# A change to a kernel

A Trainium2 kernel in raw Bass. Each change is traced through the code before it is run; then its result is given, and at the end why.

## The inputs

From the reference program:

~~~python
D_MODEL = 1024
BATCH = 1
SEQ = 256
DEPTH = 2
MEM_LEN = 256
ROPE_THETA = 500000.0
ROPE_FRAC = 4
LN_EPS = 1e-5
NEG_INF = -1e30
DEEPNORM_ALPHA = (2 * DEPTH) ** 0.25
DEEPNORM_BETA = (8 * DEPTH) ** -0.25
A_HEADS = 4
A_QK_DIM = D_MODEL // 32
A_V_DIM = 2 * A_QK_DIM
A_QBLK = 128
B_HEADS = 6
B_HEAD_DIM = D_MODEL // 16
B_GROUPS = ((128, 1), (512, 4), (2048, 16))
C_HEADS = 4
C_K_DIM = 3 * D_MODEL // 64
C_V_DIM = 3 * D_MODEL // 32
C_GATE_RANK = 16
C_GATE_TAU = 16.0
C_CHUNK = 16
IN_SPLITS = (
    A_HEADS * 2 * A_QK_DIM, A_HEADS * 2 * A_QK_DIM, A_HEADS * A_V_DIM,
    B_HEADS * B_HEAD_DIM, B_HEADS * B_HEAD_DIM, B_HEADS * B_HEAD_DIM,
    C_HEADS * C_K_DIM, C_HEADS * C_K_DIM, C_HEADS * C_V_DIM, C_HEADS * C_V_DIM,
    C_GATE_RANK,
)
IN_BOUNDS = tuple(int(c) for c in np.cumsum((0,) + IN_SPLITS))
IN_COLS = IN_BOUNDS[-1]
VALUE_SLOTS = (2, 5, 8)
XA_HEADS = 4
XA_HEAD_DIM = D_MODEL // XA_HEADS
N_EXPERTS = 8
TOP_K = 2
F_MOE = 7 * D_MODEL // 2
~~~

The reference program's inputs, by name, type and shape:

~~~text
x: float32 [1, 256, 1024]
mem: float32 [1, 256, 1024]
positions: int32 [1, 256]
w_in: float32 [2, 1024, 3088]
lam_q1: float32 [2, 32]
lam_k1: float32 [2, 32]
lam_q2: float32 [2, 32]
lam_k2: float32 [2, 32]
diff_norm_g: float32 [2, 64]
gla_wa2: float32 [2, 16, 192]
gla_ba: float32 [2, 192]
gla_norm_g: float32 [2, 96]
w_out: float32 [2, 1024, 1024]
ln_mix_g: float32 [2, 1024]
ln_mix_b: float32 [2, 1024]
xa_wq: float32 [2, 1024, 1024]
xa_wkv: float32 [2, 1024, 2048]
xa_wo: float32 [2, 1024, 1024]
ln_xa_g: float32 [2, 1024]
ln_xa_b: float32 [2, 1024]
ffd_w13: float32 [1, 1024, 5632]
ffd_w2: float32 [1, 2816, 1024]
moe_router: float32 [1, 1024, 8]
moe_w13: float32 [1, 8, 1024, 7168]
moe_w2: float32 [1, 8, 3584, 1024]
ln_ffn_g: float32 [2, 1024]
ln_ffn_b: float32 [2, 1024]
~~~

## The kernel

This version passes the check below. Parts that the changes do not touch are left out, as marked.

~~~python
import math
from contextlib import ExitStack
import numpy as np
import concourse.bass as bass
from concourse import mybir
F32 = mybir.dt.float32
I32 = mybir.dt.int32
F32R = mybir.dt.float32r
ALU = mybir.AluOpType
ACT = mybir.ActivationFunctionType
AX = mybir.AxisListType.X
P = 128
D = 1024
S = 256
T = S // P
KC = D // P
N = 512
DEPTH = 2
# ... lines 19 to 22 left out
AH, AQ, AV = 4, 32, 64
BH, BD = 6, 64
CH, CK, CV, CR = 4, 48, 96, 16
TAU = 16.0
XH, XD = 4, 256
A_Q, A_K, A_VAL = 0, 256, 512
B_Q, B_K, B_VAL = 768, 1152, 1536
C_Q, C_K, C_VAL, C_G, C_RANK = 1920, 2112, 2304, 2688, 3072
IN_COLS = 3088
F_DENSE = 2816
NE, F_MOE = 8, 3584
# ... lines 34 to 40 left out
IN_P, KV_P, OUT_P, Q_P, O_P = 6, 4, 2, 2, 2
# ... lines 42 to 49 left out
HALF_AT = {name: i for i, name in enumerate(DENSE_HALVES)}
# ... lines 51 to 56 left out
def high_homes():
    homes = {}
    turn = 0
    for l, n, g in SPLIT_HALVES:
# ... lines 61 to 71 left out
        else:
            stage = (n - IN_P - KV_P) // 2
            at = 2 * ((n - IN_P - KV_P) % 2) + g
# ... lines 75 to 83 left out
UNITS = 7
# ... lines 85 to 89 left out
LEVELS = 7
# ... lines 91 to 93 left out
def shape_constants():
# ... lines 95 to 103 left out
    level = np.zeros((P, LEVELS, P // 2), np.int32)
    for v in range(LEVELS):
        half = (P // 2) >> v
# ... lines 107 to 118 left out
def bass_decoder(nc, a, out):
    ctx = ExitStack()
    with ctx:
        def sb(name, shape, dt=F32):
            return ctx.enter_context(nc.sbuf_tensor(name, shape, dt))
        def sem(name):
            return ctx.enter_context(nc.semaphore(name))
# ... lines 126 to 132 left out
        ident, before, ones, place = (square[:, n, :] for n in range(4))
# ... lines 134 to 191 left out
        o_tok = late[:, 8192:10240].rearrange("p (t d) -> p t d", t=T)
        dec = late[:, 10240:14336].rearrange("p (v n) -> p v n", v=8)
# ... lines 194 to 202 left out
        memT = sb("memT", [P, KC, S])
        centred = memT[:, 0:D // S, :].rearrange("p c s -> p (c s)")
        h = sb("h", [P, T, IN_COLS])
        hflat = h[:, :, :].rearrange("p t n -> p (t n)")
        h_hi = h_r[:, :, :].rearrange("p t n -> p (t n)")[:, 0:F_DENSE // P * S].rearrange("p (c s) -> p c s", s=S)
        h_lo = late_r[:, 2048:2048 + F_DENSE // P * S].rearrange("p (c s) -> p c s", s=S)
        q_tok = h[:, :, 0:D]
        o_xa = h[:, :, D:2 * D]
# ... lines 211 to 217 stand in the diff
                "dec_early": late_r[:, 10240:12288], "keys": late_r[:, 4096:6144], "v_mem": late_r[:, 6144:8192],
                "probs": late_r[:, 14336:16384], "xT": xT_r[:, :, :].rearrange("p c s -> p (c s)")}
        high_split = {"h_qk": h_r[:, :, A_Q:B_VAL].rearrange("p t (s n) -> p s t n", s=2)[:, :, :, 0:N],
                      "h_gate": h_r[:, :, 2 * D:3 * D].rearrange("p t (s n) -> p s t n", s=2)}
        pT = qk[:, 0, :, :].rearrange("p n s -> p (n s)").rearrange("p (c s) -> p c s", c=8)
        memT_lo = sb("memT_lo", [P, KC, S], F32R)[:, :, :]
        mask_a = sb("mask_a", [P, T, S])
        mask_b = sb("mask_b", [P, T, S])
        level = sb("level", [P, LEVELS, P // 2], I32)
        lamv = sb("lamv", [P, DEPTH, 4, AQ])
        g_a = sb("g_a", [P, DEPTH, AV])
        g_c = sb("g_c", [P, DEPTH, CV])
# ... lines 230 to 243 left out
        oa_sq = decay_sum[:, :, :, :].rearrange("p b t s -> p (b t s)").rearrange("p (t n) -> p t n", t=T)
        lamp = sb("lamp", [P, 2, AQ])
        lams = sb("lams", [P, 4])
# ... lines 247 to 249 left out
        ps = ctx.enter_context(nc.psum_tensor("ps", [P, 8, N], F32))
# ... lines 251 to 261 left out
        acc_taken = [sem(f"acc_taken{b}") for b in range(4)]
        tp_ready = [sem(f"tp_ready{b}") for b in range(4)]
# ... lines 264 to 270 stand in the diff
        z_psum, z_abs, z_ln = sem("z_psum"), sem("z_abs"), sem("z_ln")
        angles, trig_ready = sem("angles"), sem("trig_ready")
# ... lines 273 to 278 left out
        gate_silu = sem("gate_silu")
        scores_ready, score_taken = sem("scores_ready"), sem("score_taken")
        max_ready, probs_ready, diff_ready = sem("max_ready"), sem("probs_ready"), sem("diff_ready")
        turn_ready, turn_taken, pv_done = sem("turn_ready"), sem("turn_taken"), sem("pv_done")
# ... lines 283 to 291 stand in the diff
        xo_ready, xo_taken = sem("xo_ready"), sem("xo_taken")
        var_ready, rstd_ready = sem("var_ready"), sem("rstd_ready")
# ... lines 294 to 318 left out
        vstep = sem("vstep")
        sstep = sem("sstep")
# ... lines 321 to 327 stand in the diff
                TURN[name, l] = 2 + 6 * l + n
        def acc_use(l, n):
            return l * L1_ACC + (n if n < IN_P else n - KV_P)
        def w_panel(l, n):
            def cols(w, c0, width=N):
                return w.rearrange("(c p) n -> p c n", p=P)[:, :, c0:c0 + width]
            for w, count in ((a["w_in"][l], IN_P), (a["xa_wkv"][l], KV_P), (a["w_out"][l], OUT_P),
# ... lines 335 to 344 left out
        def dense_src(l, n, g):
            src = w_panel(l, n)
# ... lines 347 to 365 left out
        def piece_bank(i):
            return (1, 1, 5, 7, 5, 2, 3, 1)[i]
        def piece_out(i):
            n, t = divmod(i, 2)
            if n < 2:
                return kT[:, 2 * i:2 * i + 2, :].rearrange("p c s -> p (c s)")
            return v_mem[:, t, (n - 2) * N:(n - 1) * N]
# ... lines 373 to 379 left out
        def wait_used(engine, index):
# ... lines 381 to 386 left out
            elif IN_P <= n < IN_P + KV_P:
                engine.wait_ge(kv_psum, 2 * KV_P * l + 2 * (n - IN_P) + 2)
# ... lines 389 to 396 stand in the diff
        @block.sync
        def _(sp):
# ... lines 399 to 401 left out
            sp.dma_start(ident, a["square"][:, 0, :]).then_inc(x_in, 16)
# ... lines 403 to 407 left out
            def load_constants():
# ... lines 409 to 420 left out
                ):
                    sp.dma_start(dst, src).then_inc(const_in, 16)
# ... lines 423 to 425 left out
            def load_ln(k):
# ... lines 427 to 430 left out
                for n, w in enumerate((g, b)):
                    sp.dma_start(ln_gb[:, n, :], a[w][l:l + 1, :].to_broadcast([P, D])).then_inc(ln_in, 16)
            def dense(l, n):
                for g in range(1 if n == L1 - 1 else 2):
                    at = HALF_AT[l, n, g]
                    if at == 0:
                        continue
                    if at >= DENSE_SLOTS:
                        wait_used(sp, at - DENSE_SLOTS)
                    sp.dma_start(raw_half(l, n, g), dense_src(l, n, g)).then_inc(dense_in[at % DENSE_SLOTS], 16)
# ... lines 441 to 460 left out
            def item_half(q, i, e):
                if q < 4 * MOE_PAIRS:
                    c0 = (q // 2 % 2) * F_MOE + q // 4 * N
                    r = 4 * (q % 2)
                    src = a["moe_w13"][0, e].rearrange("(c p) n -> p c n", p=P)[:, r:r + 4, c0:c0 + N]
                else:
                    r = 2 * (q - 4 * MOE_PAIRS)
                    src = a["moe_w2"][0, e].rearrange("(c p) n -> p c n", p=P)[:, r:r + 2, :]
                slot = ring[:, RAW_ORDER[q % RAW_SLOTS], :].rearrange("p (c n) -> p c n", c=4 if q < 4 * MOE_PAIRS else 2)
                sp.dma_start(slot, src).then_inc(raw_in[q % RAW_SLOTS], 16)
# ... lines 471 to 489 left out
            with sp.If(n_items > NE):
                with sp.Fori(NE, n_items) as i:
                    e = sp.value_load(table_i[0:1, bass.ds(i - (NE - 1), 1)], min_val=0, max_val=NE - 1)
                    item_halves(i, e)
            for m, (t, at) in enumerate(((0, slice(0, D)), (1, slice(0, N)), (1, slice(N, D)))):
                sp.wait_ge(ln_done, T * 5 + m + 1)
                sp.dma_start(out[0].rearrange("(t p) d -> p t d", p=P)[:, t, at], acc[:, t, at]).then_inc(out_done, 16)
            sp.wait_ge(out_done, 16 * 3)
        @block.gpsimd
        def _(pool):
            pool.memset(above[:, 0, :, :, :], 1.0).then_inc(warm_set, 1)
# ... lines 501 to 522 stand in the diff
                    power(POWERS * l + 3 + n, slice(n % T, n % T + 1))
        @block.scalar
        def _(act):
            step = [0]
            def done(ins):
                step[0] += 1
                ins.then_inc(sstep, 1)
                act.wait_ge(sstep, step[0])
            def take(l, n, t, dst, signal):
# ... lines 532 to 534 left out
                act.copy(dst, ps[:, b, :]).then_inc(signal, 1)
                act.wait_ge(signal, signal_count[signal.name] + 1)
                signal_count[signal.name] += 1
                act.sem_inc(acc_taken[b], 1)
# ... lines 539 to 552 left out
            def split_high(count):
                for _ in range(count):
                    k = dense_splits[0]
                    name = SPLIT_HALVES[k]
                    at = HALF_AT[name]
                    act.wait_ge(dense_in[at % DENSE_SLOTS], 16 * (at // DENSE_SLOTS + 1))
                    if HIGH_BEFORE[name]:
                        wait_used(act, HALF_AT[HIGH_BEFORE[name]])
                    act.copy(high_half(*name), as_high(raw_half(*name), *name)).then_inc(dense_hi, 1)
                    dense_splits[0] += 1
            def take_piece(l, i):
                act.wait_ge(kv_psum, 2 * KV_P * l + i + 1)
                act.copy(piece_out(i), ps[:, piece_bank(i), :]).then_inc(kv_act, 1)
# ... lines 566 to 568 left out
            )):
                act.dma_start(dst, src, allow_slow_non_contiguous=(n == 0)).then_inc(pos_in, 16)
            def first_high():
                act.wait_ge(first_in, 16)
                act.copy(high_half(*SPLIT_HALVES[0])[:, 0:2, :], raw_half(*SPLIT_HALVES[0])[:, 0:2, :]).then_inc(first_hi, 1)
            def rest_high():
                act.wait_ge(dense_in[0], 16)
                act.copy(high_half(*SPLIT_HALVES[0])[:, 2:4, :], raw_half(*SPLIT_HALVES[0])[:, 2:4, :]).then_inc(dense_hi, 1)
# ... lines 577 to 581 left out
            def high(q, i, first=False):
# ... lines 583 to 585 left out
                act.copy(w_hi[:, q % SPLIT_SLOTS, :], ring[:, RAW_ORDER[q % RAW_SLOTS], :]).then_inc(hi_ready, 1)
# ... lines 587 to 590 left out
            for l in range(DEPTH):
                for n in range(IN_P):
# ... lines 593 to 606 left out
                    if n == 1:
                        act.wait_ge(rank_in, 16 * (l + 1))
                        act.copy(wr_hi, w_rank[:, l, :, :]).then_inc(wr_high, 1)
                    if n == 2:
                        act.wait_ge(rankT_psum, l + 1)
                        act.copy(rankT, ps[0:CR, 4, 0:S]).then_inc(rankT_sb, 1)
                        act.wait_ge(lam_dots, l + 1)
                        act.activation(lams[:, 0:2], lams[:, 0:2], ACT.Exp).then_inc(lam_exps, 1)
# ... lines 615 to 619 left out
                    if n == 4:
                        split_high(1)
                        act.wait_ge(decT_psum, l + 1)
                        act.copy(tr[:, 14:16, :], ps[:, 6, :].rearrange("p (b s) -> p b s", b=2)).then_inc(decT_sb, 1)
# ... lines 624 to 630 left out
                        act.copy(cpad[:, :, CH:2 * CH, 0:CK],
                                 h[:, :, C_K:C_VAL].rearrange("p t (h k) -> p t h k", h=CH)).then_inc(cqk_ready, 1)
# ... lines 633 to 640 left out
                def exps(u):
                    act.wait_ge(max_ready, UNITS * l + u + 1)
                    for i in range(4):
                        w = P * ((u if u < 4 else i) % 2 + 1)
                        ins = act.activation(s4[:, u % 2, i, 0:w], s4[:, u % 2, i, 0:w], ACT.Exp,
                                             bias=nmax[:, u % 2, i:i + 1], accum_out=sums[:, 4 * u + i:4 * u + i + 1])
                    ins.then_inc(probs_ready, 1)
# ... lines 648 to 653 stand in the diff
                    c0, c1 = (0, 2) if u < 4 and u % 2 == 0 else (2, 6) if u < 4 else (0, 6)
                    if c0 == 0:
                        ins = act.copy(pT[:, 0:2, :], ps[:, 2, 0:2 * P].rearrange("p (c s) -> p c s", c=2))
                        if c1 > 2:
                            done(ins)
# ... lines 659 to 669 stand in the diff
                split_high(1)
                take_piece(l, 5)
# ... lines 672 to 674 left out
                take_piece(l, 6)
                act.wait_ge(level_scores, GSTEPS * (l + 1))
                for hp in range(2):
                    act.copy(stx[:, :, hp, :], ps[:, 4 + 2 * hp, 0:S].rearrange("p (b s) -> p b s", b=2))\
                        .then_inc(cross_taken, 1)
                for t in range(T):
                    act.wait_ge(gla_out, T * l + t + 1)
                    act.activation(gla_sq[:, t, :], ps[:, 2 + t, 0:CH * CV], ACT.Square).then_inc(gla_square, 1)
# ... lines 683 to 689 left out
                def cross_exps(t):
                    act.wait_ge(xmax_ready, T * l + t + 1)
                    for i in range(XH):
                        ins = act.activation(s4[:, t, i, :], cross_bank(t, i), ACT.Exp, bias=nmax[:, t, i:i + 1],
                                             scale=XD ** -0.5, accum_out=sums[:, 4 * t + i:4 * t + i + 1])
# ... lines 695 to 733 left out
                if l == 0:
                    for n in range(FFN_CHUNKS + 1):
                        if n < FFN_CHUNKS:
                            w = min(N, F_DENSE - n * N)
                            for t in range(T):
# ... lines 739 to 744 left out
                                act.sem_inc(acc_taken[t], 1)
# ... lines 746 to 761 left out
            def misc(j, i, dst, groups, signal):
# ... lines 763 to 765 left out
                act.copy(dst, ps[:, 6 + b, 0:groups * P].rearrange("p (c s) -> p c s", c=groups)).then_inc(signal, 1)
# ... lines 767 to 770 left out
            act.sem_inc(g_taken, 1)
            def take_y(i):
                for n in range(2):
# ... lines 774 to 777 left out
                    act.copy(y_hi[:, n * N:(n + 1) * N], ps[:, 4 + n, :]).then_inc(y_high, 1)
            def item(i, first=False):
                for q in range(SPLIT_SLOTS if first else 0, ITEM_HALVES):
                    high(q, i)
                    if first and q == 5:
                        act.wait_ge(gate_diff, 1)
                        act.activation(rmx[:, 2, :], rmx[:, 2, :], ACT.Exp).then_inc(gate_exp, 1)
# ... lines 785 to 813 left out
        def _(dve):
            step = [0]
            def done(ins):
                step[0] += 1
                ins.then_inc(vstep, 1)
                dve.wait_ge(vstep, step[0])
            signal_count = {h_dve.name: 0, q_dve.name: 0}
            def take(l, n, t, dst, signal):
# ... lines 822 to 827 left out
                dve.sem_inc(acc_taken[b], 1)
# ... lines 829 to 834 left out
            def norm_of(columns, width):
                done(dve.tensor_scalar(var[:, columns], var[:, columns], 1.0 / width, EPS, ALU.mult, ALU.add))
                dve.sem_inc(var_ready, 1)
            def layer_norm(k, xx, t, of_squares=None, parts=1):
# ... lines 839 to 844 left out
                dve.sem_inc(var_ready, 1)
# ... lines 846 to 849 left out
                for m in range(parts):
                    at = slice(m * D // parts, (m + 1) * D // parts)
                    done(dve.scalar_tensor_tensor(xx[:, at], xx[:, at], rstd[:, t:t + 1], ln_gb[:, 1, at], ALU.mult, ALU.add))
                    dve.sem_inc(ln_done, 1)
            def residual(l, n0, n, t):
# ... lines 855 to 859 left out
                dve.sem_inc(acc_taken[b], 1)
                done(dve.bn_stats(stats[:, t, n, :], xs))
            x_turns, dense_splits = [0], [0]
            def turn_split(m, tiles=range(T), low_into=None, high=x_hi, low=x_lo):
                for t in tiles:
                    for g in range(2):
                        x_turns[0] += 1
                        at = (slice(None), slice(4 * g, 4 * g + 4), slice(t * P, (t + 1) * P))
                        dve.wait_ge(x_split, x_turns[0])
                        into = low[at] if low_into is None else low_into[t][:, 4 * g:4 * g + 4, :]
                        dve.tensor_tensor(into, ps[:, 4 + 2 * t + g, :].rearrange("p (c s) -> p c s", c=4),
                                          high[at].bitcast(F32), ALU.subtract).then_inc(tp_taken[2 * t + g], 1)
            def split_low(count):
                for _ in range(count):
                    k = dense_splits[0]
                    name = SPLIT_HALVES[k]
                    dve.wait_ge(dense_hi, k + 1)
# ... lines 877 to 885 stand in the diff
                                  w_hi[:, q % SPLIT_SLOTS, :].bitcast(F32), ALU.subtract).then_inc(lo_ready, 1)
# ... lines 887 to 891 left out
            first_low(slice(0, 2))
            dve.wait_ge(dense_hi, 1)
            first_low(slice(2, 4)).then_inc(dense_lo, 1)
# ... lines 895 to 910 left out
            dve.sem_inc(angles, 1)
# ... lines 912 to 925 left out
            def level_exponents(v):
                half = (P // 2) >> v
                sums_v = decay_sum[:, :, :, :].rearrange("p a t s -> p (a t s)").rearrange("p (n w) -> p n w", w=2 * half)
                into = dec[:, v, :].rearrange("p (n w) -> p n w", w=2 * half)
# ... lines 930 to 937 left out
            for l in range(DEPTH):
                lam_init = 0.8 - 0.6 * math.exp(-0.3 * l)
                for n in range(IN_P):
# ... lines 941 to 958 left out
                    if n == 1:
# ... lines 960 to 962 left out
                        dve.sem_inc(lam_dots, 1)
                        done(dve.tensor_scalar(g_a[:, l, :], g_a[:, l, :], 1.0 - lam_init, None, ALU.mult))
                    if n == 2:
# ... lines 966 to 969 left out
                        dve.sem_inc(rope_done, 1)
                    if n == 3:
# ... lines 972 to 976 left out
                        dve.sem_inc(z_abs, 1)
# ... lines 978 to 1003 left out
                def masked_max(u):
                    U = UNITS * l + u
                    dve.wait_ge(scores_ready, U + 1)
# ... lines 1007 to 1017 left out
                    dve.sem_inc(score_taken, 1)
# ... lines 1019 to 1026 left out
                    dve.sem_inc(max_ready, 1)
                def difference(u):
# ... lines 1029 to 1039 stand in the diff
                                                       rs[:, 2 * j:2 * j + 1], s4[:, u % 2, 2 * j + 1, 0:w],
                                                       ALU.mult, ALU.add)
                    ins.then_inc(diff_ready, 1)
                masked_max(0)
                oa = o_tok[:, :, 0:S].rearrange("p t (h k) -> p t h k", h=AH)
                for u in range(UNITS):
                    if u + 1 < UNITS:
# ... lines 1047 to 1050 left out
                        split_low(1)
                    if u == 2:
# ... lines 1053 to 1073 stand in the diff
                        split_low(1)
                        dve.wait_ge(rstd_ready, POWERS * l + 1)
                    if u == 6:
                        rb = rstd[:, :].rearrange("p (t h) -> p t h", t=T).unsqueeze(3).to_broadcast([P, T, AH, AV])
                        done(dve.tensor_tensor(oa, oa, rb, ALU.mult))
                        gb = g_a[:, l, :].unsqueeze(1).to_broadcast([P, AH, AV])
                        for t in range(T):
                            dve.tensor_tensor(oa[:, t], oa[:, t], gb, ALU.mult)
                def dilated_output():
                    done(dve.reciprocal(rsum[:, 16:28], sums[:, 16:28]))
                    for t in range(T):
                        rv = rsum[:, 16 + t:28:2].unsqueeze(2).to_broadcast([P, BH, BD])
                        done(dve.tensor_tensor(o_tok[:, t, S:S + BH * BD].rearrange("p (h k) -> p h k", h=BH),
                                               ps[:, 1 - t, 0:BH * BD].rearrange("p (h k) -> p h k", h=BH), rv, ALU.mult))
                dve.wait_ge(dec_exp, l + 1)
                qk_all = tr[:, 10:14, :].rearrange("p b s -> p (b s)")
                def products(s):
                    half = P if s > LEVELS else P >> s
# ... lines 1092 to 1110 stand in the diff
                    dve.wait_ge(level_scores, GSTEPS * l + s + 1)
# ... lines 1112 to 1125 stand in the diff
                split_low(1)
                dve.wait_ge(pv_done, UNITS * (l + 1))
                dilated_output()
                dve.sem_inc(dilated_taken, 1)
                for s in range(LEVELS + 1):
                    if s + 2 < GSTEPS:
                        products(s + 2)
                    combine(s)
# ... lines 1134 to 1139 stand in the diff
                    norm_of(slice(4 * t, 4 * t + 4), CV)
                for t in range(T):
                    dve.wait_ge(rstd_ready, POWERS * l + t + 2)
                    oc = o_tok[:, t, S + BH * BD:D].rearrange("p (h k) -> p h k", h=CH)
# ... lines 1144 to 1150 stand in the diff
                split_low(1)
                turn_split(TURN["mix", l], (1,))
                split_low(2)
                out_p = IN_P + KV_P
# ... lines 1155 to 1168 left out
                def cross_max(t):
# ... lines 1170 to 1173 left out
                    dve.sem_inc(xmax_ready, 1)
                def cross_output(t):
# ... lines 1176 to 1184 left out
                    dve.sem_inc(xo_taken, 1)
# ... lines 1186 to 1213 left out
                else:
                    pairs = [P, NE, NE]
                    def centre(t):
                        done(dve.bn_aggr(mv[:, t, :], stats[:, t, :, :]))
                        done(dve.tensor_scalar(var[:, t:t + 1], mv[:, t, 1:2], EPS, None, ALU.add))
                        dve.sem_inc(var_ready, 1)
# ... lines 1220 to 1224 left out
                    def scale(t, g):
                        at = slice(g * N, (g + 1) * N)
# ... lines 1227 to 1229 left out
                    def choose(t):
# ... lines 1231 to 1244 left out
                        dve.sem_inc(chosen_ready, 1)
# ... lines 1246 to 1256 left out
                    dve.sem_inc(ln_done, 1)
# ... lines 1258 to 1268 left out
                    dve.sem_inc(ln_done, 1)
                if l == 0:
                    for n in range(FFN_CHUNKS + 1):
                        if n < FFN_CHUNKS:
# ... lines 1273 to 1275 left out
                            for t in range(T):
# ... lines 1277 to 1284 left out
                                dve.sem_inc(acc_taken[2 + t], 1)
# ... lines 1286 to 1289 left out
                        if n >= 1:
                            m = n - 1
                            c = min(4, F_DENSE // P - 4 * m)
                            for t in range(T):
                                at = (slice(None), slice(4 * m, 4 * m + c), slice(t * P, (t + 1) * P))
                                dve.wait_ge(h_split, 2 * m + t + 1)
                                dve.tensor_tensor(h_lo[at],
                                                  ps[:, 4 + 2 * (m % 2) + t, 0:c * P].rearrange("p (c s) -> p c s", c=c),
                                                  h_hi[at].bitcast(F32), ALU.subtract).then_inc(hT_sb[t], 1)
# ... lines 1299 to 1306 left out
                    dve.sem_inc(router_scaled, 1)
# ... lines 1308 to 1328 left out
            dve.sem_inc(he_ready, 1)
            dve.sem_inc(y_split, 2)
# ... lines 1331 to 1340 left out
            def gate_logits():
# ... lines 1342 to 1346 left out
                dve.sem_inc(gate_diff, 1)
# ... lines 1348 to 1356 left out
            def extra_items(part):
# ... lines 1358 to 1375 left out
                else:
                    done(dve.tensor_scalar(table[:, 4:5], table[:, 0:1], -1.0, None, ALU.add))
                    done(dve.tensor_copy(table_i[:, :], table[:, :]))
                    dve.sem_inc(table_ready, 1)
# ... lines 1380 to 1437 left out
            dve.sem_inc(last_added, 1)
# ... lines 1439 to 1444 left out
        def _(pe):
# ... lines 1446 to 1492 left out
            def piece(l, i, chunks=range(KC)):
                n, t = divmod(i, 2)
                if chunks[0] == 0:
                    if i == 0:
                        pe.wait_ge(acc_taken[1], acc_use(l, 4) // 2 + 1)
# ... lines 1498 to 1504 stand in the diff
                    if n < 2:
                        block, c0 = divmod(step, 4)
                        parts = (2 * c0, 2 * c0 + 1)
                    else:
                        parts = (step,)
                    for k in parts:
                        g, c = divmod(k, 4)
                        if c == 0 and t == 0 and (n >= 2 or block == 0):
                            pe.wait_ge(dense_lo, SPLIT_AT[l, IN_P + n, g] + 1)
                        for m, (p, q) in enumerate(HI_LO):
                            rows_of = (memT_hi, memT_lo)[p]
                            weights = low_half(l, IN_P + n, g)[:, c, :] if q else high_chunk(l, IN_P + n, g, c)
                            first, last = k == 0 and m == 0, k == KC - 1 and m == 2
                            if n < 2:
                                ins = pe.matmul(ps[:, piece_bank(i), block * S:(block + 1) * S],
                                                weights[:, (2 * t + block) * P:(2 * t + block + 1) * P],
                                                rows_of[:, k, :], start=first, stop=last)
                            else:
                                ins = pe.matmul(ps[:, piece_bank(i), :], rows_of[:, k, t * P:(t + 1) * P], weights,
                                                start=first, stop=last)
                        if k == 3 and t == 1 and (n >= 2 or block == 1):
                            ins.then_inc(dense_used, 1)
                if chunks[-1] == KC - 1:
                    ins.then_inc(kv_psum, 1)
# ... lines 1529 to 1537 left out
            for l in range(DEPTH):
# ... lines 1539 to 1585 left out
                def turn_heads(r, bank):
                    for c in range(2):
                        blk = 2 * r + c
                        for t in range(T):
                            if blk < 4:
                                src = h[:, t, blk * P:(blk + 1) * P]
                            elif blk < 10:
                                src = h[:, t, B_Q + (blk - 4) * P:B_Q + (blk - 3) * P]
                            else:
                                src = cpad[:, t, 2 * (blk - 10):2 * (blk - 9), :].rearrange("p h k -> p (h k)")
# ... lines 1596 to 1616 left out
                def scores(u):
                    pe.wait_ge(score_taken, 4 * (UNITS * l + u)) if u or l else None
# ... lines 1619 to 1628 left out
                    ins.then_inc(scores_ready, 1)
                def turn_probs(u):
# ... lines 1631 to 1637 left out
                    for t in range(T):
                        if u < 4 and t != u % 2:
                            continue
                        for j in range(2):
                            src = s4[:, u % 2, 2 * j + (0 if u < 4 else t), :]
                            for kt in range(t + 1):
                                blk = j * (t + 1) + kt
                                ins = pe.transpose(ps[:, 2 + t, blk * P:(blk + 1) * P], src[:, kt * P:(kt + 1) * P], ident)
                    ins.then_inc(turn_ready, 1)
                def values(u):
# ... lines 1648 to 1654 stand in the diff
                        for j in range(2):
                            if u < 4:
                                hd = 2 * (u // 2) + j
                                o, v0 = ps[:, 0, t * S + AV * hd:t * S + AV * (hd + 1)], A_VAL + AV * hd
                            else:
                                hd = 2 * (u - 4) + j
                                o, v0 = ps[:, 1 - t, BD * hd:BD * (hd + 1)], B_VAL + BD * hd
# ... lines 1662 to 1664 left out
                    ins.then_inc(pv_done, 1)
# ... lines 1666 to 1669 left out
                for u in range(UNITS):
# ... lines 1671 to 1695 left out
                    elif u == 5:
                        piece(l, 3, range(7, 8))
                    else:
                        piece(l, 4, range(2, 6))
                    turn_probs(u)
                    piece(l, (0, 1, 1, 2, 3, 4, 4)[u], ((7,), (3,), (7,), (5,), (2, 3), (0, 1), (6, 7))[u])
                    values(u)
                pe.wait_ge(score_taken, 4 * UNITS * (l + 1))
                for s in range(GSTEPS):
# ... lines 1705 to 1712 stand in the diff
                        for pair in range(2):
                            for t in range(T):
                                b = 2 * pair + t
                                at = slice(t * P, (t + 1) * P)
                                for hp in range(2):
                                    r = slice(64 * hp, 64 * hp + 64)
                                    ins = pe.matmul(ps[:, 4 + 2 * hp, b * P:(b + 1) * P], tr[r, 12 + pair, at],
# ... lines 1720 to 1728 stand in the diff
                                r = slice(64 * hp, 64 * hp + 64)
                                ins = pe.matmul(ps[:, 4 + 2 * hp, pair * P:(pair + 1) * P], qk[r, s % 2, 1, pair * S:pair * S + P],
                                                qk[r, s % 2, 0, pair * P:(pair + 1) * P], start=True, stop=True)
                    ins.then_inc(level_scores, 1)
                    if s == 0:
                        piece(l, 5, range(0, 3))
                    elif s <= 3:
                        piece(l, 5, range(s + 2, s + 3))
                    elif s == 4:
                        piece(l, 5, range(6, 8))
                        piece(l, 6, range(0, 2))
# ... lines 1740 to 1767 stand in the diff
                pe.wait_ge(kv_act, KV_ACT * (l + 1))
                gemm(l, IN_P + KV_P, (1,))
                pe.wait_ge(ln_done, T * 3 * l + 1)
                turn_tile(TURN["x1", l], x, 0)
                gemm(l, IN_P + KV_P + 1, (1,))
                q_p = IN_P + KV_P + OUT_P
# ... lines 1774 to 1895 left out
                else:
# ... lines 1897 to 1912 left out
                    def rank(t):
                        pe.wait_ge(chosen_ready, t + 1)
                        at = ps[:, 5 - t, 0:NE]
# ... lines 1916 to 1981 left out
            pe.sem_inc(half_used, SPLIT_SLOTS)
# ... lines 1983 to 2006 left out
            def item(i, first=False):
                for q in range(4 * MOE_PAIRS):
# ... lines 2009 to 2017 left out
                    products(i, q, 2 * (n % 2) + g, xe_hi, xe_lo, chunks, slice(0, N)).then_inc(half_used, 1)
# ... lines 2019 to 2084 left out
~~~

## The check

Each version is built for the chip and then run in the instruction-level simulator with its race detector on. The run must end, and the outputs must be finite and agree with the reference within bounds. A version can fail by a data race, a semaphore race, a deadlock, NaN or inf, wrong values, a read of memory that it has not written, or a refusal by the build. The simulator fills memory that was never written with NaN and refuses most reads of bytes that still belong to an earlier tile.

## Change 1, to the kernel above

~~~diff
--- before.py
+++ after.py
@@ -211,7 +211,7 @@
         cpad = sb("cpad", [P, T, 3 * CH, 64])
         qk = sb("qk", [P, 2, 2, 2 * S])
         spare = ring[:, RAW_SLOTS - 1, :]
-        st = spare[:, 0:8 * P].rearrange("p (b h s) -> p b h s", b=4, h=2)
+        st = spare[:, 0:8 * P].rearrange("p (h b s) -> p h b s", b=4, h=2)
         stx = spare[:, 8 * P:12 * P].rearrange("p (b h s) -> p b h s", b=2, h=2)
         high = {"spare": ring_r[:, RAW_SLOTS - 1, :], "ring": ring_r[:, DENSE_SLOTS, :], "o_tok": late_r[:, 8192:10240], "dec_late": late_r[:, 12288:14336],
                 "qk": qk_r[:, :, :, :].rearrange("p m n s -> p (m n s)"), "tr": late_r[:, 2048:4096],
@@ -264,7 +264,7 @@
         tp_taken = [sem(f"tp_taken{b}") for b in range(4)]
         h_act, h_dve = sem("h_act"), sem("h_dve")
         kv_psum = sem("kv_psum")
-        kv_act, kv_dve = sem("kv_act"), sem("kv_dve")
+        kv_act = sem("kv_act")
         q_act, q_dve = sem("q_act"), sem("q_dve")
         wr_high, wr_ready = sem("wr_high"), sem("wr_ready")
         rankT_psum, rankT_sb = sem("rankT_psum"), sem("rankT_sb")
@@ -283,9 +283,9 @@
         oa_taken, dilated_taken = sem("oa_taken"), sem("dilated_taken")
         dec_diff, dec_exp = sem("dec_diff"), sem("dec_exp")
         level_ready, level_scores, level_taken = sem("level_ready"), sem("level_scores"), sem("level_taken")
-        zeros_ready, cross_taken = sem("zeros_ready"), sem("cross_taken")
+        cross_taken = sem("cross_taken")
         gla_out, gla_square = sem("gla_out"), sem("gla_square")
-        gate_scaled = sem("gate_scaled")
+        oa_squared = sem("oa_squared")
         mixed = sem("mixed")
         xs_ready, xmax_ready, xp_ready = sem("xs_ready"), sem("xmax_ready"), sem("xp_ready")
         xturn_ready, xturn_taken = sem("xturn_ready"), sem("xturn_taken")
@@ -321,7 +321,7 @@
         pstep = sem("pstep")
         CONSTS = 13
         POWERS = 3 + 3 * T
-        KV_ACT, KV_DVE = 6, 2
+        KV_ACT = 8
         TURN = {"x0": 0, "mem": 1}
         for l in range(DEPTH):
             for n, name in enumerate(("mix", "x1", "q", "xa", "x2", "x3")):
@@ -389,8 +389,8 @@
             else:
                 u = acc_use(l, n)
                 engine.wait_ge(acc_ready[2 * (u % 2) + 1], u // 2 + 1)
-        def level_bank(s):
-            return 5 if s % 2 else 7
+        def level_bank(s, hp):
+            return (5 if s % 2 else 4) + 2 * hp
         def cross_bank(t, i):
             return ps[:, 4 + 2 * t + i // 2, i % 2 * S:(i % 2 + 1) * S]
         block = ctx.enter_context(nc.Block())
@@ -501,22 +501,11 @@
             pool.memset(mhalf[:, :], -0.5).then_inc(pstep, 1)
             pool.memset(cpad[:, :, :, CK:64], 0.0).then_inc(pstep, 1)
             pool.wait_ge(pstep, 2)
-            def clear(parity):
-                pool.memset(qk[:, parity, :, :], 0.0).then_inc(zeros_ready, 1)
             def power(k, c):
                 pool.wait_ge(var_ready, k + 1)
                 pool.tensor_tensor(rstd[:, c], var[:, c], mhalf[:, c], ALU.pow).then_inc(rstd_ready, 1)
             for l in range(DEPTH):
-                pool.wait_ge(scores_ready, UNITS * l + 1)
-                clear(1)
                 power(POWERS * l, slice(0, 8))
-                pool.wait_ge(pv_done, UNITS * (l + 1))
-                clear(0)
-                pool.wait_ge(gate_silu, l + 1)
-                for t in range(T):
-                    gate = h[:, t, C_G:C_RANK].rearrange("p (h k) -> p h k", h=CH)
-                    pool.tensor_tensor(gate, gate, g_c[:, l, :].unsqueeze(1).to_broadcast([P, CH, CV]), ALU.mult)\
-                        .then_inc(gate_scaled, 1)
                 for t in range(T):
                     power(POWERS * l + 1 + t, slice(4 * t, 4 * t + 4))
                 for n in range(3 * T):
@@ -648,6 +637,9 @@
                 exps(0)
                 split_high(1)
                 for u in range(UNITS):
+                    if u == 4:
+                        act.wait_ge(pv_done, UNITS * l + 4)
+                        act.copy(o_tok[:, :, 0:S], ps[:, 0, :].rearrange("p (t n) -> p t n", t=T)).then_inc(oa_taken, 1)
                     if u + 1 < UNITS:
                         exps(u + 1)
                     act.wait_ge(turn_ready, UNITS * l + u + 1)
@@ -659,11 +651,15 @@
                     if c1 == 6:
                         ins = act.copy(pT[:, 2:6, :], ps[:, 3, :].rearrange("p (c s) -> p c s", c=4))
                     ins.then_inc(turn_taken, 1)
-                    if u in (0, 4, 6):
-                        take_piece(l, (0, None, None, None, 2, None, 4)[u])
+                    for i in ((0,), (), (), (1,), (2,), (3,), (4,))[u]:
+                        take_piece(l, i)
+                    if u == 4:
+                        act.wait_ge(dec_diff, l + 1)
+                        act.wait_ge(oa_taken, l + 1)
+                        act.activation(oa_sq, o_tok[:, :, 0:S], ACT.Square).then_inc(oa_squared, 1)
+                        act.activation(dec[:, 0:4, :], dec[:, 0:4, :], ACT.Exp, scale=-1.0)
                     if u == 5:
-                        act.wait_ge(dec_diff, l + 1)
-                        act.activation(dec, dec, ACT.Exp, scale=-1.0).then_inc(dec_exp, 1)
+                        act.activation(dec[:, 4:8, :], dec[:, 4:8, :], ACT.Exp, scale=-1.0).then_inc(dec_exp, 1)
                     if u in (2, 3, 5):
                         split_high(1)
                 act.activation(h[:, :, C_G:C_RANK], h[:, :, C_G:C_RANK], ACT.Silu).then_inc(gate_silu, 1)
@@ -877,9 +873,6 @@
                     dve.tensor_tensor(as_high(low_half(*name), *name), as_high(raw_half(*name), *name),
                                       high_half(*name).bitcast(F32), ALU.subtract).then_inc(dense_lo, 1)
                     dense_splits[0] += 1
-            def take_piece(l, i):
-                dve.wait_ge(kv_psum, 2 * KV_P * l + i + 1)
-                dve.tensor_copy(piece_out(i), ps[:, piece_bank(i), :]).then_inc(kv_dve, 1)
             def low(q, i):
                 dve.wait_ge(hi_ready, ITEM_HALVES * i + (q + 1))
                 dve.tensor_tensor(w_lo[:, q % SPLIT_SLOTS, :], ring[:, RAW_ORDER[q % RAW_SLOTS], :],
@@ -1029,11 +1022,10 @@
                     dve.wait_ge(probs_ready, UNITS * l + u + 1)
                     rs = rsum[:, 4 * u:4 * u + 4]
                     done(dve.reciprocal(rs, sums[:, 4 * u:4 * u + 4]))
-                    done(dve.tensor_scalar(rs[:, 1::2], rs[:, 1::2], lams[:, 3:4], None, ALU.mult))
                     w = P * (u % 2 + 1)
                     for j in range(2):
                         ins = dve.tensor_scalar(s4[:, u % 2, 2 * j + 1, 0:w], s4[:, u % 2, 2 * j + 1, 0:w],
-                                                rs[:, 2 * j + 1:2 * j + 2], None, ALU.mult)
+                                                rs[:, 2 * j + 1:2 * j + 2], lams[:, 3:4], ALU.mult, ALU.mult)
                     done(ins)
                     for j in range(2):
                         ins = dve.scalar_tensor_tensor(s4[:, u % 2, 2 * j, 0:w], s4[:, u % 2, 2 * j, 0:w],
@@ -1053,21 +1045,14 @@
                         for v in range(2):
                             level_exponents(v)
                     if u == 3:
-                        take_piece(l, 1)
                         split_low(1)
                     if u == 4:
                         for v in range(2, LEVELS):
                             level_exponents(v)
                         cross_exponents()
                         dve.sem_inc(dec_diff, 1)
-                    if u == 6:
-                        take_piece(l, 3)
-                    if u == 4:
-                        dve.wait_ge(pv_done, UNITS * l + 4)
-                        done(dve.tensor_copy(o_tok[:, :, 0:S], ps[:, 0, :].rearrange("p (t n) -> p t n", t=T)))
-                        dve.sem_inc(oa_taken, 1)
                     if u == 5:
-                        done(dve.tensor_tensor(oa_sq, o_tok[:, :, 0:S], o_tok[:, :, 0:S], ALU.mult))
+                        dve.wait_ge(oa_squared, l + 1)
                         done(dve.tensor_reduce(var[:, :].rearrange("p (t h) -> p t h", t=T),
                                                oa_sq.rearrange("p t (h k) -> p t h k", h=AH), AX, ALU.add))
                         norm_of(slice(0, 8), AV)
@@ -1092,19 +1077,10 @@
                     qs, ks = (qk_all[:, 2 * S * n:2 * S * (n + 1)].rearrange("p (m w) -> p m w", w=2 * half) for n in range(2))
                     ds = dec[:, s - 1, :].rearrange("p (m w) -> p m w", w=2 * half)
                     upper, lower = slice(half, 2 * half), slice(0, half)
-                    if s <= 2:
-                        dve.wait_ge(zeros_ready, 2 * l + s)
-                    else:
+                    if s >= 3:
                         dve.wait_ge(level_scores, GSTEPS * l + s - 1)
-                    if s <= LEVELS:
-                        into = qk[:, s % 2, 0, :].rearrange("p (b h n i) -> p b h n i", b=4, h=2, i=half)
-                        for hp in range(2):
-                            r = slice(64 * hp, 64 * hp + 64)
-                            q4, d4 = (v[r, :, upper].rearrange("p (b n) i -> p b n i", b=4) for v in (qs, ds))
-                            dve.tensor_tensor(into[r, :, hp], q4, d4, ALU.mult)
-                    else:
-                        dve.tensor_tensor(qk[:, s % 2, 0, 0:S].rearrange("p (m i) -> p m i", i=half), qs[:, :, upper],
-                                          ds[:, :, upper], ALU.mult)
+                    dve.tensor_tensor(qk[:, s % 2, 0, 0:S].rearrange("p (m i) -> p m i", i=half), qs[:, :, upper],
+                                      ds[:, :, upper], ALU.mult)
                     dve.tensor_tensor(qk[:, s % 2, 1, :].rearrange("p (m w) -> p m w", w=2 * half)[:, :, lower],
                                       ks[:, :, lower], ds[:, :, lower], ALU.mult).then_inc(level_ready, 1)
                 def combine(s):
@@ -1112,14 +1088,15 @@
                     if s == 0:
                         for hp in range(2):
                             src = ps[:, 4 + 2 * hp, :].rearrange("p (b q) -> p b q", b=4)
-                            ins = dve.tensor_tensor(st[:, :, hp], src, ident.unsqueeze(1).to_broadcast([P, 4, P]), ALU.mult)
+                            ins = dve.tensor_tensor(st[:, hp], src, ident.unsqueeze(1).to_broadcast([P, 4, P]), ALU.mult)
                     else:
                         half = P >> s
                         n = P // (2 * half)
-                        into = st.rearrange("p b h (n w) -> p (b h) n w", n=n)[:, :, :, half:]
-                        mask = level[:, s - 1, :].rearrange("p (n i) -> p n i", n=n).unsqueeze(1).to_broadcast([P, 8, n, half])
-                        ins = dve.copy_predicated(into, mask,
-                                                  ps[:, level_bank(s), :].rearrange("p (m n i) -> p m n i", m=8, n=n))
+                        mask = level[:, s - 1, :].rearrange("p (n i) -> p n i", n=n).unsqueeze(1).to_broadcast([P, 4, n, half])
+                        for hp in range(2):
+                            into = st[:, hp].rearrange("p b (n w) -> p b n w", n=n)[:, :, :, half:]
+                            src = ps[:, level_bank(s, hp), 0:S].rearrange("p (b n i) -> p b n i", b=4, n=n)
+                            ins = dve.copy_predicated(into, mask, src)
                     done(ins)
                     dve.sem_inc(level_taken, 1)
                 products(1)
@@ -1134,6 +1111,10 @@
                     if s == 2:
                         split_low(1)
                 split_low(1)
+                dve.wait_ge(gate_silu, l + 1)
+                for t in range(T):
+                    gate = h[:, t, C_G:C_RANK].rearrange("p (h k) -> p h k", h=CH)
+                    dve.tensor_tensor(gate, gate, g_c[:, l, :].unsqueeze(1).to_broadcast([P, CH, CV]), ALU.mult)
                 for t in range(T):
                     dve.wait_ge(gla_square, T * l + t + 1)
                     done(dve.tensor_reduce(var[:, 4 * t:4 * t + 4], gla_sq[:, t, :].rearrange("p (h k) -> p h k", h=CH), AX, ALU.add))
@@ -1144,7 +1125,6 @@
                     done(dve.tensor_tensor(oc, ps[:, 2 + t, 0:CH * CV].rearrange("p (h k) -> p h k", h=CH),
                                            rstd[:, 4 * t:4 * t + 4].unsqueeze(2).to_broadcast([P, CH, CV]), ALU.mult))
                     oc = o_tok[:, t, S + BH * BD:D]
-                    dve.wait_ge(gate_scaled, T * l + t + 1)
                     done(dve.tensor_tensor(oc, oc, h[:, t, C_G:C_RANK], ALU.mult))
                     dve.sem_inc(mixed, 1)
                 turn_split(TURN["mix", l], (0,))
@@ -1498,7 +1478,7 @@
                     if i == 1:
                         pe.wait_ge(kv_act, KV_ACT * l + 1)
                     if i == 4:
-                        pe.wait_ge(kv_act, KV_ACT * l + 2)
+                        pe.wait_ge(kv_act, KV_ACT * l + 3)
                     if i == 7:
                         pe.wait_ge(dilated_taken, l + 1)
                 for step in chunks:
@@ -1648,7 +1628,7 @@
                     pe.wait_ge(turn_taken, UNITS * l + u + 1)
                     if u == 4:
                         pe.wait_ge(oa_taken, l + 1)
-                        pe.wait_ge(kv_dve, KV_DVE * l + 1)
+                        pe.wait_ge(kv_act, KV_ACT * l + 2)
                     for t in range(T):
                         if u < 4 and t != u % 2:
                             continue
@@ -1705,8 +1685,7 @@
                     if s:
                         pe.wait_ge(level_ready, (GSTEPS - 1) * l + s)
                     if s == 1:
-                        pe.wait_ge(kv_act, KV_ACT * l + 3)
-                        pe.wait_ge(kv_dve, KV_DVE * (l + 1))
+                        pe.wait_ge(kv_act, KV_ACT * l + 5)
                     if s >= 2:
                         pe.wait_ge(level_taken, (LEVELS + 1) * l + s - 1)
                     if s == 0:
@@ -1720,9 +1699,11 @@
                                                     tr[r, 10 + pair, at], start=True, stop=True)
                     elif s <= LEVELS:
                         for b in range(4):
-                            at = slice(b * P, (b + 1) * P)
-                            ins = pe.matmul(ps[:, level_bank(s), at], qk[:, s % 2, 1, at], qk[:, s % 2, 0, at],
-                                            start=True, stop=True)
+                            at, up = slice(b * P, (b + 1) * P), slice(b * (P // 2), (b + 1) * (P // 2))
+                            for hp in range(2):
+                                r = slice(64 * hp, 64 * hp + 64)
+                                ins = pe.matmul(ps[:, level_bank(s, hp), up], qk[r, s % 2, 1, at], qk[r, s % 2, 0, up],
+                                                start=True, stop=True)
                     else:
                         for pair in range(2):
                             for hp in range(2):
@@ -1740,28 +1721,27 @@
                     elif s <= 6:
                         piece(l, 6, range(s - 3, s - 2))
                     elif s == 7:
-                        piece(l, 6, range(4, 6))
+                        piece(l, 6, range(4, 5))
                     else:
-                        piece(l, 6, range(6, 8))
-                        piece(l, 7, range(0, 1))
+                        piece(l, 6, range(5, 8))
                 pe.wait_ge(level_taken, (LEVELS + 1) * (l + 1))
                 for t in range(T):
-                    pe.wait_ge(kv_act, KV_ACT * l + 4 + t)
+                    pe.wait_ge(kv_act, KV_ACT * l + 6 + t)
                     if t == 1:
                         pe.wait_ge(cross_taken, 2 * (l + 1))
                     for hd in range(CH):
                         pair, hp = divmod(hd, 2)
                         o = ps[:, 2 + t, CV * hd:CV * (hd + 1)]
                         v0 = C_VAL + CV * hd
-                        ins = pe.matmul(o, st[:, 2 * pair + t, hp, :], h[:, t, v0:v0 + CV], start=True, stop=(t == 0))
+                        ins = pe.matmul(o, st[:, hp, 2 * pair + t, :], h[:, t, v0:v0 + CV], start=True, stop=(t == 0))
                         if t == 1:
                             ins = pe.matmul(o, stx[:, pair, hp, :], h[:, 0, v0:v0 + CV], start=False, stop=True)
                     ins.then_inc(gla_out, 1)
-                piece(l, 7, range(1, 6))
+                piece(l, 7, range(0, 5))
                 for t in range(T):
                     pe.wait_ge(mixed, T * l + t + 1)
                     turn_tile(TURN["mix", l], o_tok, t)
-                piece(l, 7, range(6, 8))
+                piece(l, 7, range(5, 8))
                 turned(TURN["mix", l], 0)
                 gemm_pair(l, IN_P + KV_P, 0)
                 turned(TURN["mix", l], 1)
~~~

### Trace

1. Hunks in order.
 - `st` changes from (b h s) to (h b s) in `spare`.
 - `kv_dve`, `zeros_ready` and `gate_scaled` go; `oa_squared` is added; `KV_ACT` goes 6 to 8.
 - `level_bank(s, hp)` now gives 5/7 for odd s and 4/6 for even s.
 - Pool loses both `qk` clears and the gate multiply.
 - ACT gains the bank 0 copy to `o_tok`, pieces 1 and 3, the square into `oa_sq`, and a split `dec` exp.
 - DVE loses `take_piece`, the copy and the square; `difference` fuses lambda; `products` and `combine` use packed queries and two banks; the gate multiply arrives.
 - PE waits change for pieces, `values(4)`, s=1 and the GLA outputs; level matmuls run on K=64; pieces 6 and 7 are re-cut.

2. `st` layout. It still takes 8·128 columns of `spare`, with `stx` after it at 8P. The s=0 write is `st[:, hp]`, [P,4,128], against bank 4+2hp viewed as 4×128. The reader is `st[:, hp, 2 * pair + t, :]`. The s=0 PE loop uses `b = 2 * pair + t`, so index b matches. `combine` indexes `st[:, hp]` as well. Closed.

3. Piece counts. ACT takes 0 (u=0), 1 (u=3), 2 (u=4), 3 (u=5), 4 (u=6), then 5 and 6; the old total of 6 without pieces 1 and 3 implies piece 7 in the omitted part. The total is 8 per layer, equal to `KV_ACT`.
 - Piece 1 waits +1 (piece 0, the same bank 1).
 - Piece 4 on bank 5 waits +3: pieces 0, 1, 2 taken, and piece 2 was bank 5.
 - `values(4)` writes banks 0 and 1: `KV_ACT * l + 2` means piece 1 has left bank 1.
 - s=1 writes banks 5 and 7: +5 covers piece 3 (bank 7) and piece 4 (bank 5).
 - GLA t=0 writes bank 2: +6 is piece 5. t=1 writes bank 3: +7 is piece 6.
 All increments come from one in-order engine, so each count names one piece.

4. Does the new ACT order make a cycle? At u=3, `take_piece(l, 1)` needs piece 1 chunk 7, issued in PE's u=2. At u=4, ACT waits `pv_done` 4 (`values(3)`), whose `turn_taken` 4 was given at ACT u=3. Then come the copy and `oa_taken`, `exps(5)` (needs `masked_max(5)`, at the start of DVE u=4), and `turn_ready` 5. PE `values(4)` needs `turn_taken` 5, `oa_taken` and `kv_act` 2, all given without `values(4)`.
 Next, ACT waits for piece 2, whose last chunks are in omitted PE lines, but piece 3 chunks (2,3) are issued right after `turn_probs(4)`, so piece 2 ends no later by program order of the pieces. Then ACT waits `dec_diff`, which DVE gives in u=4. DVE's u=5 wait on `oa_squared` therefore has its producer free. `masked_max(6)` needs `scores(6)` from PE u=4, issued before `values(4)`. Piece 4 at PE u=5 needs `kv_act` 3, from ACT u=4. No cycle.

5. `oa_sq` shares bytes with `decay_sum`, which DVE reads in `level_exponents` and `cross_exponents`. May ACT write it too early? The square follows `act.wait_ge(dec_diff, l + 1)`, incremented after `cross_exponents()`. A bare `sem_inc` is only sound if that function ends in a waited instruction or an explicit drain; its body is omitted. The same increment already had to publish `dec` to ACT, so the last DVE write must be complete there, and VectorE is a strict FIFO. The source `o_tok` is ordered by ACT's own wait on `oa_taken`. DVE reads after `oa_squared`, so next layer's overwrite of `decay_sum` is ordered too.

6. `dec` exp in two parts: rows 0:4 without a signal, rows 4:8 with `dec_exp`. ScalarE is strict FIFO and the increment comes on completion of the later one, so DVE's `dec_exp` wait covers both.

7. `difference`: `tensor_scalar` with two [P,1] fp32 scalars, `rs` and `lams[:, 3:4]`. The Trainium skill's VectorE page asks only that both share a dtype; they do. `rs[:, 2j+1]` no longer holds the lambda product and its only printed reader is this line. The reciprocal before it is inside `done`. Value changes by rounding only.

8. `products`. s=1: half=64, `qs` m=4, w=128; upper gives 4×64=256, filling `qk[:, 1, 0, 0:S]`. s=4: half=8, m=32, 32×8=256. s=7: half=1, m=256. s=8: half=128, m=2, 256. Block b of 128 tokens gives packed columns 64b to 64b+63, matching PE's `up`. The rewrite guard for s≥3 waits for level step s-2, the last user of that parity. For s=1, DVE has passed `scores_ready` waits at least as late as Pool's old one. For s=2 (over `pT`), `dve.wait_ge(pv_done, UNITS * (l + 1))` precedes the loop, so `values(6)` has read `pT`.

9. Keys without clearing. PE reads `qk[r, s % 2, 1, at]`, all 128 columns, but only the lower halves are fresh. Is the rest written, and can it matter? Upper key columns become output partitions outside the level's mask; `copy_predicated` does not write them into `st`, even if the products are junk. For s≥3 the rest is older products at the same parity, already read by PE.
 At s=1 and s=2 in layer 0 the rest must come from elsewhere. `pT[:, 0:6]` covers parity 0 columns 512 to 767. The remainder relies on the `"qk"` home, a full 2048-column high half. Such a half would be read by PE in the projections first, which orders it. `high_homes` is mostly omitted, so its first use before layer 0's levels is not shown. A home here cannot be live during units 0 to 6, since `pT` overlays it, so the in-projection is the natural time. This remains the one open risk.

10. Level matmuls: K=64 on rows 64hp, M=128, N=64. Zeros for the other head are no longer needed since only its own rows contract. hp=0 always goes to bank 4 or 5, hp=1 to 6 or 7, so two row tiles never write one bank together, as the PSUM page requires. Each matmul is a whole group on its own columns, so a neighbour's `start=True` costs no data.
 Reuse: s=2 (banks 4, 6) waits `level_taken` 1, combine(0). s=5 waits 4, combine(3), banks 5 and 7. s=8 (banks 4, 6) waits 7, combine(6). ACT's `stx` copy waits all nine `level_scores`, while combine(7) reads 5 and 7: no shared bank. `turn_tile` follows the `level_taken` and `cross_taken` waits.

11. `combine`: `ps[:, bank, 0:S]` as b=4, n, i; at s=1 n=1, i=64; at s=7 n=64, i=1; each is 256. Mask, target and source are all [P,4,n,half]. Two instructions then `done` on the second; FIFO covers the first.

12. Gate multiply on DVE: it waits `gate_silu`; the later read by `oc * h` comes after several `done` waits, so the same-engine read is safe. `g_c` is a constant beside `g_a`, which DVE uses already; its load wait is in omitted lines. Pool's `power` keeps its order on `var_ready`, and var/rstd writers are unchanged.

13. Bank 0 copy: `pv_done` 4 before it, `oa_taken` after it, and PE's next bank 0 write waits for that. Pieces 6 (0,1 | 2 | 3 | 4 | 5-7) and 7 (0-4 | 5-7) cover eight chunks each once; `dense_used` at k=3 stays inside the first range. The kT reader waits `KV_ACT * (l + 1)`.

14. Weighing: counts, banks and shapes close. The riskiest new access is PE's read of unrefreshed key columns in layer 0; the mask in `copy_predicated` closes its value, while its having been written rests on the `"qk"` high home. No printed line contradicts that, so the forecast is a pass, with an unwritten read as the main alternative.

Verdict before the run: it passes the check (chance of passing: 80 in 100).

### Result

The version read memory that it had not written, or went out of bounds.

~~~text
RuntimeError: Attempt to read data for sbuf tensor qk (id: 59) accessed memory that's potentially conflicting with
  - qk_r (line 180, 
~~~

## Trying a fix

Step 9 left this open. The message, cut after "line 180,", names `qk` (id 59) as read over bytes of `qk_r`: likely the unrefreshed key columns at s=1. The home it relied on cannot initialise `qk`; `products` at s=1 and s=2 must write every key column.

~~~diff
--- before.py
+++ after.py
@@ -1077,5 +1077,5 @@
                     qs, ks = (qk_all[:, 2 * S * n:2 * S * (n + 1)].rearrange("p (m w) -> p m w", w=2 * half) for n in range(2))
                     ds = dec[:, s - 1, :].rearrange("p (m w) -> p m w", w=2 * half)
-                    upper, lower = slice(half, 2 * half), slice(0, half)
+                    upper, lower = slice(half, 2 * half), slice(0, half if s > 2 else 2 * half)
                     if s >= 3:
                         dve.wait_ge(level_scores, GSTEPS * l + s - 1)
~~~

At s=1 and s=2 the key product now fills all 512 columns of its parity through `qk`, in each layer, before `level_ready`. Later levels inherit written bytes. The `dec` upper columns were already written, and the predicate drops the extra outputs. The waits that guarded the lower columns guard the whole slot, and no count or space changes. The remaining risk is a fault that this refusal hid, perhaps in omitted lines. Chance of passing: 88 in 100.

The patched version passed the check.

The pass confirms that writing the key columns under `qk` removes the refused read; the patched version was not run on a chip. The patch cures the fault that the check reports, without an added wait. If the level mask, whose filling lines are left out, drops the extra outputs as meant, no value that reaches `st` changes. It keeps the packed queries and the removed clears, and gives up only the half-width key products at s=1 and s=2. "`products` [...] must write every key column" is too strong: any suitably ordered write under `qk` would do.

## Why change 1 failed

The deciding rule is the check's: most reads, this matmul's among them, may not touch bytes that still belong to an earlier tile. Before the change, Pool's `memset(qk[:, parity, :, :], 0.0)` and its `zeros_ready` wait met it.

On a chip (not run) the stale key columns would reach only their own output partitions, since a matmul computes `lhsT.T @ rhs`. `copy_predicated` with the level mask is meant to leave those out of `st`, so only the checker objects.

The trace in hindsight. The forecast was wrong, and step 9 is where it went wrong. It found the exact read, then took being written under another name as being written.

The printed code shows this, against step 14's "No printed line contradicts that": the map entry says `qk_r`, and the only printed `qk` writes to key columns before the s=1 matmul are `pT`, in parity 0, and the `lower` products; the other product writes go to the query columns. For parity 1 nothing printed covers the upper key halves once the clear is gone. The patched version lets the s=1 and s=2 products cover them.

Step 9 also says that for s≥3 "the rest is older products at the same parity". That is false in the failing version. Column 127 of a block lies in no lower half for s=1 to 7, and at s=3 the upper columns 80 to 95 were not written by s=1 either. Its argument about the mask bears on the values and cannot answer a check on who owns the bytes.

To carry over. When a change removes or narrows a write to a buffer that shares memory with a second name, list every column that later reads still cover and find its last write under either name, which for most reads must be under the name that is read; a mask on the result does not answer the ownership check.
